# A change to a kernel

A Trainium2 kernel in raw Bass. Each change is traced through the code before it is run; then its result is given, and at the end why.

## The inputs

From the reference program:

~~~python
D_MODEL = 1024
BATCH = 1
SEQ = 512
DEPTH = 1
SSM_EXPAND = 2
D_INNER = SSM_EXPAND * D_MODEL
SSM_HEAD_DIM = 64
SSM_HEADS = D_INNER // SSM_HEAD_DIM
SSM_GROUPS = 8
SSM_HPG = SSM_HEADS // SSM_GROUPS
SSM_STATE = 128
SSM_CONV = 4
SSM_CHUNK = 128
SSM_XBC = D_INNER + 2 * SSM_GROUPS * SSM_STATE
ATT_HEAD_DIM = 64
ATT_HEADS = D_MODEL // ATT_HEAD_DIM
ATT_KV_GROUPS = 4
ATT_HPG = ATT_HEADS // ATT_KV_GROUPS
D_ATT = ATT_HEADS * ATT_HEAD_DIM
CMP_LEN = 32
CMP_STRIDE = 16
CMP_HIDDEN = 256
SEL_BLOCK = 64
SEL_TOPK = 16
WINDOW = 512
Q_BLOCK = 128
ROPE_THETA = 500000.0
ROPE_DIM = ATT_HEAD_DIM // 4
MLP_HIDDEN = 4 * D_MODEL
NORM_EPS = 1e-6
NEG = -1e30
BIG = 1e30
SPLIT_SIZES = (D_INNER, SSM_XBC, SSM_HEADS, D_ATT, 6 * ATT_KV_GROUPS * ATT_HEAD_DIM, 3 * ATT_HEADS, 2 * D_MODEL)
SPLIT_POINTS = tuple(int(v) for v in np.cumsum(SPLIT_SIZES)[:-1])
IN_COLS = sum(SPLIT_SIZES)
kernel_name = 'hybrid_ssd_nsa_gated_block'
~~~

The reference program's inputs, by name, type and shape:

~~~text
x: float32 [1, 512, 1024]
positions: int32 [1, 512]
g_norm_mix: float32 [1, 1024]
w_in: float32 [1, 1024, 10832]
conv_w: float32 [1, 4, 4096]
conv_b: float32 [1, 4096]
dt_bias: float32 [1, 32]
a_log: float32 [1, 32]
d_skip: float32 [1, 32]
g_ssm_norm: float32 [1, 2048]
w_ssm_branch: float32 [1, 2048, 1024]
cmp_pe_k: float32 [1, 32, 64]
cmp_pe_v: float32 [1, 32, 64]
w_cmp_k1: float32 [1, 2048, 256]
w_cmp_k2: float32 [1, 256, 64]
w_cmp_v1: float32 [1, 2048, 256]
w_cmp_v2: float32 [1, 256, 64]
w_attn_branch: float32 [1, 1024, 1024]
w_o: float32 [1, 1024, 1024]
g_norm_mlp: float32 [1, 1024]
w_up: float32 [1, 1024, 4096]
w_down: float32 [1, 4096, 1024]
g_norm_final: float32 [1024]
~~~

## The kernel

This version passes the check below. Parts that the changes do not touch are left out, as marked.

~~~python
from contextlib import ExitStack
import numpy as np
import concourse.bass as bass
from concourse import mybir
F32 = mybir.dt.float32
F32R = mybir.dt.float32r
BF16 = mybir.dt.bfloat16
I32 = mybir.dt.int32
ALU = mybir.AluOpType
ACT = mybir.ActivationFunctionType
AX = mybir.AxisListType
P = 128
S = 512
D = 1024
KT = D // P
NC = S // P
D_INNER = 2048
HEADS = 32
GROUPS = 8
# ... lines 20 to 23 left out
HD = 64
A_HEADS = 16
KVG = 4
# ... lines 27 to 39 left out
C_AG = C_KV + 6 * KVG * HD
C_MIX = C_AG + 3 * A_HEADS
# ... lines 42 to 44 left out
U_SSM = U_Q + 8
U_MIX = U_SSM + 6 * GROUPS
# ... lines 47 to 90 left out
        self.before, self.per = self.n, per
# ... lines 92 to 95 left out
def build(nc, a, out):
    ctx = ExitStack()
    with ctx:
# ... lines 99 to 102 left out
        def sb(name, shape, dt=F32, offset=None):
            size = 4 if dt in (F32, F32R, I32) else 2
            nbytes = (int(np.prod(shape[1:])) * size + 31) // 32 * 32
            where = at[0] if offset is None else offset
            if offset is None:
                at[0] += nbytes
            assert where + nbytes <= 229344, (name, where + nbytes)
            return nc.alloc_sbuf_tensor_at(name, list(shape), dt, offset=where)
# ... lines 111 to 117 left out
        mean_ssm = sb("mean_ssm", [P, P])
# ... lines 119 to 121 left out
        eps_col = sb("eps_col", [P, 8])
# ... lines 123 to 129 left out
        raw = [sb(f"raw{i}", [P, KT * P]) for i in range(2)]
        whi = [sb(f"whi{i}", [P, KT * P], F32R) for i in range(2)]
        wlo = [sb(f"wlo{i}", [P, KT * P], F32R) for i in range(2)]
        h_hi = sb("h_hi", [P, KT, S], F32R)
        h_lo = sb("h_lo", [P, KT, S], F32R)
        o_hi = sb("o_hi", [P, KT, S], F32R)
        o_lo = sb("o_lo", [P, KT, S], F32R)
        region = at[0]
        x_sb = sb("x_sb", [P, NC, D])
        xn = sb("xn", [P, NC, D])
        sq_junk = sb("sq_junk", [P, D])
# ... lines 141 to 147 left out
        kcx = sb("kcx", [P, 2, KVG, S])
        kT = sb("kT", [P, 2, 2, S])
        vtok = sb("vtok", [P, 2, NC, KVG * HD])
        assert at[0] <= region + 2 * 4 * NC * D
        at[0] = region + 2 * 4 * NC * D + 4 * D + 8 * 4 * S + 3 * 4 * S
        w1c = sb("w1c", [P, 2, 16, CMP_HID], offset=at[0] - 0)
        at[0] += 32768
        w2c = sb("w2c", [P, 2, 2, 2, HD])
# ... lines 156 to 160 left out
        cs = sb("cs", [P, 2, NC, 4, 32], offset=rt_at)
        vtmp = sb("vtmp", [P, 2, S])
        cmp_end = at[0]
        at[0] = region + 2 * 4 * NC * D
# ... lines 165 to 171 stand in the diff
        assert at[0] <= region + 2 * 4 * NC * D + 4 * D + 8 * 4 * S
        at[0] = region + 2 * 4 * NC * D + 4 * D + 8 * 4 * S + 3 * 4 * S
        q_s = sb("q_s", [P, 4, S])
        q_r = sb("q_r", [P, 4, S])
# ... lines 176 to 183 left out
        assert at[0] <= region + 2 * 4 * NC * D + 4 * D + 8 * 4 * S + 3 * 4 * S + 32768
        at[0] = region
        y_hi = sb("y_hi", [P, 2 * KT, S], F32R)
        y_lo = sb("y_lo", [P, 2 * KT, S], F32R)
        after_y = at[0]
        grp = sb("grp", [P, 6, S])
        xdt = sb("xdt", [P, NC, HPG * HD])
        xdd_at = at[0]
        xdd = sb("xdd", [P, NC - 1, HPG * HD])
# ... lines 193 to 197 left out
        prev = sb("prev", [P, NC - 1, HPG * HD])
        dtab = sb("dtab", [P, NC - 1, HPG * HD])
# ... lines 200 to 202 left out
        sq = xdt[:].rearrange("p (j c) n -> p j (c n)", j=2)
        rs = btok[:].rearrange("p c n -> p (c n)")
        at[0] = after_y
        m_hi = sb("m_hi", [P, KT, S], F32R)
        m_lo = sb("m_lo", [P, KT, S], F32R)
        sig = sb("sig", [P, 2, S])
        mt = sb("mt", [P, 2, S])
# ... lines 210 to 221 left out
        V_CW, V_CB, V_GMIX, V_GSSM, V_GMLP, V_PE, V_D = 0, 128, 160, 168, 184, 192, 224
        bank = [ctx.enter_context(nc.psum_tensor(f"bank{i}", [P, 512], F32)) for i in range(8)]
# ... lines 224 to 226 left out
        unit_done = sem("unit_done")
# ... lines 228 to 271 left out
        hid_zeroed = sem("hid_zeroed")
        hidr_ready = sem("hidr_ready")
        kvc_summed = sem("kvc_summed")
        kvc_ready = sem("kvc_ready")
# ... lines 276 to 278 left out
        cs_ready = sem("cs_ready")
        cs_read = sem("cs_read")
# ... lines 281 to 316 left out
        eo_ready = sem("eo_ready")
# ... lines 318 to 321 left out
        yln_ready = sem("yln_ready")
# ... lines 323 to 325 left out
        ylo_ready = sem("ylo_ready")
        ssm_steps = sem("ssm_steps")
        mix_sig = sem("mix_sig")
        mix_sum = sem("mix_sum")
        mix_part = sem("mix_part")
        mhi_ready = sem("mhi_ready")
        mlo_ready = sem("mlo_ready")
# ... lines 333 to 350 left out
        w_in = a["w_in"][0]
        def columns(weight, row0, col, width=P):
# ... lines 353 to 357 left out
        def _(sp):
# ... lines 359 to 376 left out
            sp.dma_start(pos_i[:], a["positions"].to_broadcast([P, S])).then_inc(small_loaded, 16)
# ... lines 378 to 382 left out
            load(0, 0, columns(w_in, 0, C_DT))
            load(1, 1, columns(w_in, 0, C_AG))
            for j in range(12):
                load(U_KV + j, j % 2, columns(w_in, 0, C_KV + P * j))
                if j == 1:
                    for i, name in enumerate(("w_cmp_k1", "w_cmp_v1")):
                        sp.dma_start(w1c[:, i], a[name][0].rearrange("(j p) n -> p j n", p=P)).then_inc(cmpw_loaded, 16)
                    for i, name in enumerate(("w_cmp_k2", "w_cmp_v2")):
                        for e in range(2):
                            sp.dma_start(w2c[:, i, :, e, :],
                                         a[name][0].rearrange("(j p) n -> p j n", p=P)).then_inc(cmpw_loaded, 16)
            with sp.Fori(0, 2) as rr:
                for j in range(4):
# ... lines 396 to 398 left out
                    dst = raw[j % 2][:].rearrange("p (k e n) -> p k e n", k=KT, e=2)
                    for e in range(2):
                        head = rr * 2 + ((2 * pp + e) * R + r2)
                        sp.dma_start(dst[:, :, e, :], columns(w_in, 0, head * HD + C_Q, HD)).then_inc(raw_loaded[j % 2], 16)
            with sp.Fori(1, GROUPS + 1) as after:
                for j, (width, col) in enumerate(((256, C_XS), (256, C_XS + P), (P, C_B), (P, C_C),
                                                  (256, C_Z), (256, C_Z + P))):
                    load(after * 6 + (U_SSM - 6 + j), j % 2, columns(w_in, 0, after * width + (col - width)))
# ... lines 407 to 415 stand in the diff
                return weight[bass.ds(row, 2 * P), half * 512:(half + 1) * 512].rearrange("(k p) n -> p k n", p=P)
            for j in range(8):
                load(U_WO + j, j % 2, rows(a["w_o"][0], (j % 4) * 2 * P, j // 4))
                if j == 2:
                    sp.wait_ge(unit_done, U_WO)
                    sp.dma_start(x1[:], a["x"][0].rearrange("(c p) n -> p c n", p=P)).then_inc(x1_loaded, 16)
            with sp.Fori(0, 4) as q:
                for j in range(8):
                    load(q * 16 + (U_MLP + j), j % 2, columns(a["w_up"][0], 0, q * D + j * P))
                for j in range(8):
                    load(q * 16 + (U_MLP + 8 + j), j % 2, rows(a["w_down"][0], q * D + (j % 4) * 2 * P, j // 4))
            sp.wait_ge(unit_done, U_MLP)
            sp.dma_start(gfin[:], a["g_norm_final"].rearrange("(a n) -> a n", a=1).to_broadcast([P, D])).then_inc(gfin_loaded, 16)
# ... lines 429 to 436 left out
        MIX_LANDED = SSM_LANDED + 16 * 3 * GROUPS
# ... lines 438 to 441 left out
        def _(pool):
            nc.gpsimd.memset(ones[:], 1.0).then_inc(ones_set, 1)
            nc.gpsimd.memset(mean_ssm[:], GROUPS / D_INNER).then_inc(ones_set, 1)
            nc.gpsimd.memset(eps_col[:], EPS).then_inc(ones_set, 1)
            with pool.Fori(0, UNITS // 2) as pair:
# ... lines 447 to 451 left out
        def _(act):
            def split(u, slot, landed):
                act.wait_ge(raw_loaded[slot], landed)
                if not (isinstance(u, int) and u < 2):
                    act.wait_ge(unit_done, u - 1)
# ... lines 457 to 478 left out
            act.wait_ge(unit_done, 1)
# ... lines 480 to 485 left out
            nc.scalar.activation(dtw[:, 4, :], dtw[:, 3, :], ACT.Ln).then_inc(dt_log, 1)
            split(3, 1, loaded(3))
            nc.scalar.activation(ag[:], bank[1][0:48, :], ACT.Sigmoid).then_inc(unit_read[1], 1)
            for j in range(12):
# ... lines 490 to 495 left out
                if kind in (3, 5):
                    b = kind // 4
                    act.wait_ge(unit_done, u + 1)
# ... lines 499 to 509 left out
                if j in (6, 10):
                    i = j // 10
                    act.wait_ge(hid_summed, i + 1)
                    act.wait_ge(hid_zeroed, 1)
# ... lines 514 to 516 left out
            with act.Fori(0, 2) as rr:
                for j in range(4):
                    act.wait_ge(unit_done, rr * 4 + (U_Q + j + 1))
                    act.wait_ge(raw_loaded[j % 2], rr * 64 + (KV_LANDED + 64) if j < 2 else rr * 48 + (KV_LANDED + 96))
                    nc.scalar.activation(whi[j % 2][:], raw[j % 2][:], ACT.Copy).then_inc(whi_ready, 1)
                    nc.scalar.activation(q_s[:, j, :], bank[j % 2][:], ACT.Copy,
                                         scale=float(HD) ** -0.5).then_inc(q_copied, 1)
# ... lines 524 to 526 left out
                def exp(n):
# ... lines 528 to 531 left out
                    nc.scalar.activation(prob[n % 3][:, 0:w], score_bank(n)[:, 0:w], ACT.Exp,
                                         bias=nmax[:, n % 4:n % 4 + 1],
                                         accum_out=esum[:, n % 4:n % 4 + 1]).then_inc(exp_ready, 1)
                def high_out(g4):
                    i, g = divmod(g4, KVG)
                    act.wait_ge(pv_done, rr * 64 + (4 * g4 + 4))
                    nc.scalar.activation(o_hi[:, bass.ds(rr + 2 * g, 1), i * P:(i + 1) * P],
# ... lines 539 to 560 left out
                    if n % 4 == 1 and n > 4:
                        high_out(n // 4 - 1)
                high_out(15)
            def split_next(landed, done, slot):
# ... lines 565 to 573 stand in the diff
                    act.wait_ge(yn_ready, g * 2 + (j + 1))
                    nc.scalar.activation(y_hi[:, bass.ds(g * 2 + j, 1), :], yt[:, j:j + 1, :], ACT.Copy).then_inc(yhi_ready, 1)
            def group(g, first):
                def arrive(j):
# ... lines 578 to 580 left out
                def conv_first(j):
                    nc.scalar.activation(grp[:, j, :], bank[j % 2][:], ACT.Identity,
                                         scale=vt[:, bass.ds(tile_of(j) + (V_CW + 3 * 32), 1)],
                                         bias=vt[:, bass.ds(tile_of(j) + V_CB, 1)]).then_inc(conv_begun, 1)
# ... lines 585 to 593 left out
                if not first:
                    norm_tail(g - 1)
# ... lines 596 to 608 left out
                for j in range(2):
                    act.wait_ge(eo_summed, g * 2 + (j + 1))
                    nc.scalar.activation(eo[:, j, :], bank[6 + j][:, P:S], ACT.Exp).then_inc(eo_ready, 1)
                for j in range(2):
                    act.wait_ge(y_gated, g * 2 + (j + 1))
                    nc.scalar.activation(sq[:, j, :], yt[:, j, :], ACT.Square).then_inc(ysq_ready, 1)
# ... lines 615 to 631 stand in the diff
                act.wait_ge(ready, count)
                for c in range(NC):
                    if c:
                        act.wait_ge(n2_sumsq[i], c)
# ... lines 636 to 640 left out
            for k in range(KT):
                act.wait_ge(xn2_turned, k + 1)
                nc.scalar.activation(h_hi[:, k, :], bank[k % 4][:], ACT.Copy,
# ... lines 644 to 656 left out
            with act.Fori(0, 3) as q:
# ... lines 658 to 661 left out
        def _(dve):
# ... lines 663 to 667 left out
            def norm_rstd(src, dst, gate_sem):
                dve.wait_ge(gate_sem, NC)
                V.tensor_scalar(stat[:, 4:8], stat[:, 0:4], 1.0 / D, EPS, ALU.mult, ALU.add).then_inc(ms_ready, 1)
# ... lines 671 to 674 left out
            for c in range(NC):
                V.tensor_scalar(xn[:, c, :], x_sb[:, c, :], stat[:, 12 + c:13 + c], None,
                                ALU.mult).then_inc(xn_ready, 1)
# ... lines 678 to 680 left out
            for k in range(KT):
                dve.wait_ge(hhi_ready, k + 1)
                V.scalar_tensor_tensor(h_lo[:, k, :], bank[3 + k % 4][:], vt[:, V_GMIX + k:V_GMIX + k + 1],
                                       h_hi[:, k, :].bitcast(F32), ALU.mult, ALU.subtract).then_inc(hlo_ready, 1)
# ... lines 685 to 694 left out
            for n, part in enumerate((PI_A, PI_B, PI_C)):
                step.wait()
                step(V.scalar_tensor_tensor(rt[:, n % 2, :], rt[:, 2, :], -part, rt[:, 1 - n % 2, :],
                                            ALU.mult, ALU.add))
            step.wait()
            step(V.tensor_scalar(rt[:, 1, :], rt[:, 0, :], np.pi / 2, None, ALU.add))
# ... lines 701 to 703 left out
            step(V.scalar_tensor_tensor(rt[:, 1, :], rt[:, 2, :], -TWO_PI, rt[:, 1, :], ALU.mult, ALU.add))
# ... lines 705 to 707 left out
            V.tensor_scalar(ropeS[:], ropeS[:], cst[:, K_F + 1:K_F + 2], None, ALU.mult).then_inc(rope_ready, 1)
            dve.wait_ge(unit_done, 1)
            V.tensor_scalar(dtw[:, 0, :], bank[0][0:HEADS, :], small[:, 0:1], None, ALU.add).then_inc(unit_read[0], 1)
            dve.wait_ge(unit_read[0], 1)
            V.scalar_tensor_tensor(dtw[:, 1, :], dtw[:, 0, :], -1.0, dtw[:, 0, :],
                                   ALU.mult, ALU.min).then_inc(dt_neg, 1)
            dve.wait_ge(dt_exp, 2)
            V.tensor_scalar(dtw[:, 3, :], dtw[:, 2, :], 1.0, None, ALU.add).then_inc(dt_one, 1)
# ... lines 716 to 720 left out
            step(V.tensor_tensor(dtw[:, 5, :], dtw[:, 5, :], dtw[:, 6, :], ALU.add))
            dve.wait_ge(dt_log, 1)
            step(V.tensor_tensor(dtw[:, 7, :], dtw[:, 4, :], dtw[:, 6, :], ALU.add))
# ... lines 724 to 726 left out
            step(V.tensor_tensor(dtw[:, 7, :], dtw[:, 7, :], dtw[:, 3, :], ALU.mult))
            step.wait()
            step(V.tensor_tensor(dtw[:, 7, :], dtw[:, 7, :], dtw[:, 2, :], ALU.mult))
            step.wait()
            V.scalar_tensor_tensor(dtw[:, 1, :], dtw[:, 0, :], 0.0, dtw[:, 7, :], ALU.max, ALU.add).then_inc(dt_ready, 1)
            dve.wait_ge(dt_ready, 1)
            V.tensor_scalar(dtw[:, 4, :], dtw[:, 1, :], small[:, 2:3], -1.0, ALU.mult, ALU.mult).then_inc(dt_ready, 1)
# ... lines 734 to 740 stand in the diff
                    V.tensor_scalar(blk[:, jj, 0:KVG * CMP].rearrange("p (g k) -> p g k", g=KVG),
                                    kcx[:, i, :, 2 * jj:2 * jj + 16 * (CMP - 1) + 1:16],
                                    vt[:, V_PE + 16 * i + jj:V_PE + 16 * i + jj + 1], None,
                                    ALU.add).then_inc(blk_ready, 1)
            for j in range(12):
                u = U_KV + j
                kind, pp = divmod(j, 2)
                if kind < 2:
                    dve.wait_ge(unit_done, u + 1)
                    for e in range(2):
                        src = bank[u % 2][e * HD:(e + 1) * HD, :]
                        step(V.tensor_copy(kcx[0:HD, kind, 2 * pp + e, :], src))
                        ins = V.tensor_copy(kcx[HD:P, kind, 2 * pp + e, 0:S - 1], src[:, 1:S])
# ... lines 754 to 757 left out
                elif kind in (2, 4):
                    b = kind // 4
                    dve.wait_ge(unit_done, u + 1)
# ... lines 761 to 767 left out
                    step(V.tensor_tensor(rtmp[:], bank[6 + pp][:], ropeS[:], ALU.mult))
                    step(V.tensor_tensor(kT[:, b, pp, :], kT[:, b, pp, :], ropeC[:], ALU.mult))
                    step.wait()
                    V.tensor_tensor(kT[:, b, pp, :], kT[:, b, pp, :], rtmp[:], ALU.add).then_inc(k_ready, 1)
# ... lines 772 to 777 left out
                if j == 4:
                    dve.wait_ge(dec_ready, 1)
                    step(V.tensor_tensor(dd[:], dtT[:, 0], decs[:, 0], ALU.mult))
                    V.tensor_copy(stri_r[:], stri).then_inc(dta_split, 1)
                    V.tensor_copy(dta_parts[:, 0], dtT[:, 1]).then_inc(dta_split, 1)
                    dve.wait_ge(dta_split, 2)
                    V.tensor_tensor(dta_parts[:, 1], dtT[:, 1], dta_parts[:, 0].bitcast(F32),
# ... lines 785 to 795 stand in the diff
                    V.tensor_copy(hidr[:].rearrange("p h g e k -> p (h g) e k"),
                                  hv.unsqueeze(2).to_broadcast([P, 8, 4, 32])).then_inc(hidr_ready, 1)
                    step(V.tensor_scalar(cbias[:], cmask, -1.0, -NEG, ALU.add, ALU.mult))
            dve.wait_ge(kvc_summed, 2)
            V.tensor_copy(vc[:].rearrange("p g d -> p (g d)"), bank[3][:, 0:256]).then_inc(kvc_ready, 1)
            step.wait()
            with dve.Fori(0, 2) as rr:
                step.loop(rr, 4 * 2 + 4 * 5 + 64)
                for j in range(4):
                    dve.wait_ge(q_swapped, rr * 4 + (j + 1))
                    if j:
                        dve.wait_ge(q_ready, rr * 4 + j)
                    step(V.tensor_tensor(rtmp[:], bank[6 + j % 2][:], ropeS[:], ALU.mult))
                    step(V.tensor_tensor(q_r[:, j, :], q_s[:, j, :], ropeC[:], ALU.mult))
# ... lines 810 to 825 stand in the diff
                    step.wait()
                    V.tensor_tensor(cp[:, 0].rearrange("p (e h) k -> p e h k", e=2), cs[:, :, i],
                                    cst8[:, 3, :].rearrange("p (e h) -> p e h", e=2).unsqueeze(3).to_broadcast([P, 2, 4, 32]),
                                    ALU.subtract).then_inc(cs_centred, 1)
                def cmp_probs(i):
                    dve.wait_ge(cs_exp, rr * NC + (i + 1))
                    step(V.tensor_reduce(cst8[:, 0, :], cp[:, 1], AX.X, ALU.add))
                    step(V.tensor_tensor(cp[:, 0], cp[:, 1], cmask[:, i, :].unsqueeze(1).to_broadcast([P, 8, 32]),
                                         ALU.mult))
# ... lines 835 to 838 left out
                    step(V.tensor_tensor(cst8[:, 2, :].rearrange("p (e m r) -> p e m r", e=2, m=2),
                                         cst8[:, 1, :].rearrange("p (e m r) -> p e m r", e=2, m=2), gates, ALU.mult))
                    step.wait()
                    V.tensor_tensor(cp[:, 2], cp[:, 0], cst8[:, 2, :].unsqueeze(2).to_broadcast([P, 8, 32]),
                                    ALU.mult).then_inc(cp_ready, 1)
# ... lines 844 to 848 left out
                def scale_probs(n):
# ... lines 850 to 855 left out
                    V.tensor_scalar(prob[n % 3][:, 0:w], prob[n % 3][:, 0:w], rsum[:, n % 4:n % 4 + 1],
                                    gate[:, i, bass.ds(rr * 2 + (16 * (br + 1) + g * R + r2), 1)],
                                    ALU.mult, ALU.mult).then_inc(prob_ready, 1)
                def low_out(g4):
                    i, g = divmod(g4, KVG)
                    dve.wait_ge(ohi_ready, rr * 16 + (g4 + 1))
                    where = (slice(None), bass.ds(rr + 2 * g, 1), slice(i * P, (i + 1) * P))
                    V.tensor_tensor(o_lo[where], bank[6 + g % 2][:, 0:P].unsqueeze(1), o_hi[where].bitcast(F32),
# ... lines 864 to 882 left out
            def norm_tail(g):
                dve.wait_ge(y_gated, g * 2 + 2)
                dve.wait_ge(yrs_ready, g + 1)
                for j in range(2):
                    V.scalar_tensor_tensor(yt[:, j, :], yt[:, j, :], vt[:, bass.ds(g * 2 + (V_GSSM + j), 1)], rs,
                                           ALU.mult, ALU.mult).then_inc(yn_ready, 1)
                for j in range(2):
                    where = bass.ds(g * 2 + j, 1)
                    dve.wait_ge(yhi_ready, g * 2 + (j + 1))
                    dve.wait_ge(yn_ready, g * 2 + (j + 1))
                    V.tensor_tensor(y_lo[:, where, :], yt[:, j:j + 1, :], y_hi[:, where, :].bitcast(F32),
                                    ALU.subtract).then_inc(ylo_ready, 1)
            steps = Steps(dve, ssm_steps)
            dve.wait_ge(dta_split, 3)
            def group(g, first):
                steps.n, steps.base = 0, g * 8
                heads = bass.ds(g * HPG, HPG)
                V.tensor_copy(dtab[:].rearrange("p c (h d) -> p c h d", h=HPG),
                              dtT[:, 1, 1:NC, heads].unsqueeze(3).to_broadcast([P, NC - 1, HPG, HD])).then_inc(dtab_ready, 1)
                def seg_operand(c):
                    if c or not first:
                        dve.wait_ge(seg_summed, g * 4 + c)
                    for part, to in enumerate((seg_hi, seg_lo)):
                        V.tensor_tensor(to[:], tri.unsqueeze(1).to_broadcast([P, HPG, P]),
                                        dta_parts[:, part, c, heads].bitcast(F32).unsqueeze(2).to_broadcast([P, HPG, P]),
                                        ALU.mult).then_inc(segr_ready, 1)
# ... lines 909 to 928 left out
                for n in range(2):
                    dve.wait_ge(x_turned, g * 2 + (n + 1))
                    src = bank[2 + n][:].rearrange("p (c h d) -> p c h d", c=2, h=HPG)
                    V.tensor_tensor(xdt[:, 2 * n:2 * n + 2].rearrange("p c (h d) -> p c h d", h=HPG), src,
                                    dtT[:, 0, 2 * n:2 * n + 2, heads].unsqueeze(3).to_broadcast([P, 2, HPG, HD]),
                                    ALU.mult).then_inc(xdt_ready, 1)
                    w = 2 - n
                    V.tensor_tensor(xdd[:, 2 * n:2 * n + w].rearrange("p c (h d) -> p c h d", h=HPG), src[:, 0:w],
                                    dd[:, 2 * n:2 * n + w, heads].unsqueeze(3).to_broadcast([P, w, HPG, HD]),
                                    ALU.mult).then_inc(xdd_ready, 1)
                dve.wait_ge(cb_done, g + 1)
                V.tensor_tensor(cbm[:], bank[5][:].rearrange("p (c l) -> p c l", c=NC),
                                tri.unsqueeze(1).to_broadcast([P, NC, P]), ALU.mult).then_inc(cbm_ready, 1)
                dve.wait_ge(cbm_ready, g + 1)
                for c in range(NC):
                    dve.wait_ge(dec_exp, g * 4 + (c + 1))
                    V.tensor_tensor(mdec[:, c], mdec[:, c], cbm[:, c, :].unsqueeze(1).to_broadcast([P, HPG, P]),
                                    ALU.mult).then_inc(mdec_ready, 1)
                dve.wait_ge(st_done, g + 1)
                V.tensor_copy(prev[:, 0, :], bank[4][:, 0:256]).then_inc(prev_ready, 1)
                for c in range(1, NC - 1):
                    dve.wait_ge(prev_ready, g * 3 + c)
                    steps(V.tensor_tensor(prev[:, c, :].rearrange("p (h d) -> p h d", h=HPG),
                                          prev[:, c - 1, :].rearrange("p (h d) -> p h d", h=HPG),
                                          decs[:, 1, c, heads].unsqueeze(2).to_broadcast([P, HPG, HD]), ALU.mult))
                    steps.wait()
                    V.tensor_tensor(prev[:, c, :], prev[:, c, :], bank[4 + c // 2][:, (c % 2) * 256:(c % 2) * 256 + 256],
                                    ALU.add).then_inc(prev_ready, 1)
                for j in range(2):
                    dve.wait_ge(yd_done, g * 2 + (j + 1))
                    steps(V.scalar_tensor_tensor(yt[:, j, :], grp[:, j, :], vt[:, bass.ds(g * 2 + (V_D + j), 1)],
                                                 bank[2 + j][:], ALU.mult, ALU.add))
                for j in range(2):
                    dve.wait_ge(eo_ready, g * 2 + (j + 1))
                    dve.wait_ge(yo_done, g * 2 + (j + 1))
                    steps(V.tensor_tensor(eo[:, j, :], bank[4 + j][:, P:S], eo[:, j, :], ALU.mult))
                    steps.wait()
                    steps(V.tensor_tensor(yt[:, j, P:S], yt[:, j, P:S], eo[:, j, :], ALU.add))
                    dve.wait_ge(unit_read[j], g + Z_READ)
                    steps.wait()
                    V.tensor_tensor(yt[:, j, :], yt[:, j, :], grp[:, 4 + j, :], ALU.mult).then_inc(y_gated, 1)
                assert steps.n == 8
            group(0, first=True)
            with dve.Fori(1, GROUPS) as g:
                group(g, first=False)
            norm_tail(GROUPS - 1)
# ... lines 975 to 985 stand in the diff
                    dve.wait_ge(mhi_ready, m * 2 + (t + 1))
                    V.tensor_tensor(m_lo[:, where, :], mt[:, 0:1, :], m_hi[:, where, :].bitcast(F32),
                                    ALU.subtract).then_inc(mlo_ready, 1)
            dve.wait_ge(x1_loaded, 16)
            for half in range(2):
                dve.wait_ge(unit_done, U_WO + 4 * half + 4)
                for c in range(NC):
                    cols = slice(half * 512, half * 512 + 512)
                    V.tensor_tensor(x1[:, c, cols], bank[4 * half + c][:], x1[:, c, cols], ALU.add).then_inc(x1_ready, 1)
            def norm_rstd2(i):
                dve.wait_ge(n2_sumsq[i], NC)
                V.tensor_scalar(stat2[:, i, 4:8], stat2[:, i, 0:4], 1.0 / D, EPS, ALU.mult, ALU.add).then_inc(n2_ms[i], 1)
# ... lines 998 to 1001 left out
            for c in range(NC):
                V.tensor_scalar(xn2[:, c, :], x1[:, c, :], stat2[:, 0, 12 + c:13 + c], None, ALU.mult).then_inc(xn2_ready, 1)
            for k in range(KT):
                dve.wait_ge(h2hi_ready, k + 1)
                V.scalar_tensor_tensor(h_lo[:, k, :], bank[k % 4][:], vt[:, V_GMLP + k:V_GMLP + k + 1],
                                       h_hi[:, k, :].bitcast(F32), ALU.mult, ALU.subtract).then_inc(h2lo_ready, 1)
            dve.sem_inc(down_added, 4)
            with dve.Fori(0, 4) as q:
                for j in range(9):
                    if j < 8:
# ... lines 1012 to 1014 left out
                        V.tensor_tensor(uf[:, j % 2, :], rel[:, j % 2, :], rel[:, j % 2, :], ALU.mult).then_inc(uf_ready, 1)
# ... lines 1016 to 1019 left out
                for half in range(2):
                    cols = slice(half * 512, half * 512 + 512)
                    for c in (2, 3, 0, 1):
                        dve.wait_ge(unit_done, q * 16 + (U_MLP + 8 + 4 * half + 4))
                        V.tensor_tensor(x1[:, c, cols], bank[4 * (1 - half) + c][:], x1[:, c, cols],
                                        ALU.add).then_inc(down_added, 1)
            norm_rstd2(1)
            dve.wait_ge(gfin_loaded, 16)
            for c in range(NC):
                V.scalar_tensor_tensor(xn2[:, c, :], x1[:, c, :], stat2[:, 1, 12 + c:13 + c], gfin[:],
                                       ALU.mult, ALU.mult).then_inc(out_ready, 1)
        @block.tensor
        def _(pe):
            T = nc.tensor
            def unit(u, slot, read=None):
# ... lines 1035 to 1045 left out
                mm.then_inc(unit_done, 1)
# ... lines 1047 to 1061 left out
            pe.wait_ge(hlo_ready, KT)
            unit(0, 0)
            unit(1, 1)
            def swap(src, bank_to, signal):
                T.matmul(bank_to[:], perm, src, start=True, stop=True).then_inc(signal, 1)
# ... lines 1067 to 1080 left out
            def hidden(i):
# ... lines 1082 to 1084 left out
                for half in range(2):
                    for jj in range(16):
                        if half == 0:
                            pe.wait_ge(blk_ready, 16 * i + jj + 1)
                        mm = T.matmul(bank[2 + i][:, half * P:(half + 1) * P].rearrange("p (g k) -> p g k", k=32)[:, :, 0:CMP],
                                      w1c[:, i, jj, half * P:(half + 1) * P],
                                      blk[:, jj, 0:KVG * CMP].rearrange("p (g k) -> p g k", k=CMP),
                                      start=(jj == 0), stop=(jj == 15))
                mm.then_inc(hid_summed, 1)
            for j in range(12):
                u = U_KV + j
                unit(u, u % 2, u // 2)
                if j == 1:
                    pe.wait_ge(dt_ready, 2)
                    pe.wait_ge(vec_ready, 1)
                    for i, row in enumerate((1, 4)):
                        for c in range(NC):
                            n = (i * NC + c) * HEADS
                            mm = T.transpose(bank[2][:, n:n + HEADS], dtw[:, row, c * P:(c + 1) * P],
                                             ident[0:HEADS, 0:HEADS])
                    mm.then_inc(dt_turned, 1)
                if j == 2:
                    pe.wait_ge(unit_read[1], 1)
                    for c in range(NC):
                        mm = T.transpose(bank[4][:, c * 48:(c + 1) * 48], ag[:, c * P:(c + 1) * P],
# ... lines 1110 to 1114 left out
                    T.matmul(bank[3][:, 0:P], stri, dta, start=True, stop=True)
                    T.matmul(bank[3][:, P:2 * P], ones[:], dta, start=True, stop=True).then_inc(dec_summed, 1)
# ... lines 1117 to 1122 left out
                if j == 7:
                    pe.wait_ge(hid_ready, 1)
                    for half in range(2):
                        mm = T.matmul(bank[2][:, 0:P], w2c[:, 0, half].rearrange("p e d -> p (e d)"),
                                      hid[:, 0, half].rearrange("p g k -> p (g k)"), start=(half == 0), stop=(half == 1))
                    mm.then_inc(kvc_summed, 1)
                if j == 11:
# ... lines 1130 to 1137 stand in the diff
            pe.wait_ge(v_ready, 4)
            with pe.Fori(0, 2) as rr:
                for j in range(4):
                    u = rr * 4 + (U_Q + j)
# ... lines 1142 to 1147 left out
                    if j:
                        if j == 3:
                            pe.wait_ge(q_ready, rr * 4 + 1)
                        pe.wait_ge(q_copied, rr * 4 + j)
                        swap(q_s[:, j - 1, :], bank[6 + (j - 1) % 2], q_swapped)
                pe.wait_ge(q_ready, rr * 4 + 2)
# ... lines 1154 to 1168 stand in the diff
                        pe.wait_ge(pcT_ready, rr * NC + i)
                    for t in range(2):
                        mm = T.transpose(bank[0][:, t * P:(t + 1) * P],
                                         cp[:, 2, 4 * t:4 * t + 4, :].rearrange("p h k -> p (h k)"), ident)
                    mm.then_inc(cp_turned, 1)
                def scores(n):
# ... lines 1175 to 1177 left out
                    rows = slice(e * HD, (e + 1) * HD)
# ... lines 1179 to 1181 left out
                    T.matmul(to[:, 0:(i + 1) * P], q_r[rows, 2 * pp + r2, i * P:(i + 1) * P],
                             kT[rows, br, pp, 0:(i + 1) * P], start=True, stop=True)
                    T.matmul(to[:, i * P:(i + 1) * P], ident_bf[:], causal_bf[:],
                             start=False, stop=True, skip_group_check=True).then_inc(s_ready, 1)
                def turn(n):
# ... lines 1187 to 1189 left out
                    for t in range(n // 16 + 1):
                        mm = T.transpose(bank[4 + n % 2][:, t * P:(t + 1) * P], prob[n % 3][:, t * P:(t + 1) * P], ident)
                    mm.then_inc(prob_turned, 1)
                def weigh(n):
                    i, b = divmod(n, 16)
                    g, r2, br = b // 4, b // 2 % 2, b % 2
                    to = bank[6 + g % 2][r2 * HD:(r2 + 1) * HD, 0:P]
                    if b % 4 == 0 and n >= 8:
                        pe.wait_ge(olo_ready, rr * 16 + (n // 4 - 1))
                    if br == 1:
                        pe.wait_ge(pcT_ready, rr * NC + (i + 1))
                        t, m = g % 2, g // 2 * 2 + r2
                        rows = slice(32 * m, 32 * m + 32)
                        T.matmul(to, vc[rows, g, :], pcT[i % 2][rows, t, :], start=False, stop=False)
                    pe.wait_ge(pT_ready, rr * 64 + (n + 1))
                    for t in range(i + 1):
                        mm = T.matmul(to, vtok[:, br, t, g * HD:(g + 1) * HD], pT[n % 2][:, t * P:(t + 1) * P],
                                      start=(br == 0 and t == 0), stop=(br == 1 and t == i))
                    mm.then_inc(pv_done, 1)
                cmp_scores()
                pe.wait_ge(q_ready, rr * 4 + 4)
# ... lines 1211 to 1217 stand in the diff
                    turn(n)
                    if n:
                        weigh(n - 1)
                    if n == 1:
                        cmp_turn(0)
                    if n % 16 == 11 and n < 48:
# ... lines 1224 to 1233 stand in the diff
                    if j < 2:
                        pe.wait_ge(unit_read[j], g + Z_READ - 1)
                    else:
                        pe.wait_ge(conv_summed, g * 4 + (j - 1))
                    unit(g * 6 + (U_SSM + j), j % 2)
                def seg(c):
# ... lines 1240 to 1242 left out
                    elif not first:
                        pe.wait_ge(eo_ready, g * 2 - 1 + c)
                    for part in (seg_hi, seg_lo):
                        mm = T.matmul(bank[6 + c % 2][:], stri_r[:], part[:].rearrange("p h l -> p (h l)"),
# ... lines 1247 to 1250 left out
                if not first:
                    norm_sum(g - 1)
# ... lines 1253 to 1256 left out
                if not first:
                    pe.wait_ge(yrs_ready, g)
                pe.wait_ge(conv_ready, g * 4 + 2)
                for n in range(2):
                    for c in range(2 * n, 2 * n + 2):
                        for j in range(2):
                            mm = T.transpose(bank[2 + n][:, (c % 2) * 256 + j * P:(c % 2) * 256 + (j + 1) * P],
# ... lines 1264 to 1266 left out
                for c in range(NC):
                    mm = T.transpose(bank[4][:, c * P:(c + 1) * P], grp[:, 2, c * P:(c + 1) * P], ident)
                mm.then_inc(b_turned, 1)
                pe.wait_ge(conv_ready, g * 4 + 4)
                for c in range(NC):
                    tok = slice(c * P, (c + 1) * P)
                    mm = T.matmul(bank[5][:, tok], grp[:, 2, tok], grp[:, 3, tok], start=True, stop=True)
# ... lines 1274 to 1278 left out
                for c in range(NC - 1):
                    mm = T.matmul(bank[4 + c // 2][:, (c % 2) * 256:(c % 2) * 256 + 256], btok[:, c, :], xdd[:, c, :],
# ... lines 1281 to 1283 left out
                for j in range(2):
                    for c in range(NC):
                        for e in range(2):
                            h = 2 * j + e
                            mm = T.matmul(bank[2 + j][e * HD:(e + 1) * HD, c * P:(c + 1) * P],
                                          xdt[:, c, h * HD:(h + 1) * HD], mdec[:, c, h, :], start=True, stop=True)
                    mm.then_inc(yd_done, 1)
                for j in range(2):
                    for c in range(1, NC):
                        mm = T.matmul(bank[6 + j][:, c * P:(c + 1) * P], dtab[:, c - 1, j * P:(j + 1) * P], tri,
# ... lines 1294 to 1296 left out
                for j in range(2):
                    for c in range(1, NC):
                        mm = T.matmul(bank[4 + j][:, c * P:(c + 1) * P], prev[:, c - 1, j * P:(j + 1) * P],
                                      grp[:, 3, c * P:(c + 1) * P], start=True, stop=True)
                    mm.then_inc(yo_done, 1)
# ... lines 1302 to 1308 stand in the diff
                    for n, part in enumerate((hi, lo)):
                        T.matmul(to[:], whi[slot][:, k * P:(k + 1) * P], part[:, k0 + k, :],
                                 start=(start and k == 0 and n == 0), stop=False)
                pe.wait_ge(wlo_ready, u + 1)
                for k in range(KT):
                    mm = T.matmul(to[:], wlo[slot][:, k * P:(k + 1) * P], hi[:, k0 + k, :],
                                  start=False, stop=(stop and k == KT - 1))
                mm.then_inc(unit_done, 1)
            def product_rows(u, slot, banks, hi, lo, k0, start, stop):
                pe.wait_ge(whi_ready, u + 1)
                for c in range(NC):
                    tok = slice(c * P, (c + 1) * P)
                    for k in range(2):
                        for n, part in enumerate((hi, lo)):
                            T.matmul(banks[c][:], part[:, k0 + k, tok], whi[slot][:, k * 512:(k + 1) * 512],
                                     start=(start and k == 0 and n == 0), stop=False)
                pe.wait_ge(wlo_ready, u + 1)
                for c in range(NC):
                    tok = slice(c * P, (c + 1) * P)
                    for k in range(2):
# ... lines 1329 to 1349 stand in the diff
                if k == 0:
                    pe.wait_ge(xn2_ready, NC)
                if k >= 4:
                    pe.wait_ge(h2lo_ready, k - 3)
                for c in range(NC):
                    mm = T.transpose(bank[k % 4][:, c * P:(c + 1) * P], xn2[:, c, k * P:(k + 1) * P], ident)
                mm.then_inc(xn2_turned, 1)
            pe.wait_ge(h2lo_ready, KT)
            with pe.Fori(0, 4) as q:
                for j in range(8):
# ... lines 1360 to 1363 left out
                    product(q * 16 + (U_MLP + j), j % 2, bank[2 + j % 2], h_hi, h_lo, 0, True, True)
                for j in range(8):
                    half, kb = divmod(j, 4)
                    if kb == 0 and half == 1:
                        pe.wait_ge(relu_ready, q * 8 + 8)
                        pe.wait_ge(down_added, q * 8 + 4)
                    pe.wait_ge(ulo_ready, q * 8 + (2 * kb + 2))
                    mm = product_rows(q * 16 + (U_MLP + 8 + j), j % 2, bank[4 * (1 - half):4 * (1 - half) + 4],
                                      u_hi, u_lo, 2 * kb, kb == 0, kb == 3)
                    mm.then_inc(unit_done, 1)
def kernel(**inputs):
# ... lines 1375 to 1385 left out
    out = nc.dram_tensor("out", (1, S, D), F32, kind="ExternalOutput").ap()
# ... lines 1387 to 1389 left out
~~~

## The check

Each version is built for the chip and then run in the instruction-level simulator with its race detector on. The run must end, and the outputs must be finite and agree with the reference within bounds. A version can fail by a data race, a semaphore race, a deadlock, NaN or inf, wrong values, a read of memory that it has not written, or a refusal by the build. The simulator fills memory that was never written with NaN and refuses most reads of bytes that still belong to an earlier tile.

## Change 1, to the kernel above

~~~diff
--- before.py
+++ after.py
@@ -165,7 +165,7 @@
         blk = sb("blk", [P, 16, P])
         hid = sb("hid", [P, 2, 2, KVG, 32])
         hidr = sb("hidr", [P, 2, KVG, 4, 32])
-        kc = sb("kc", [P, 2, P])
+        kc = sb("kc", [P, KVG, 32])
         vc = sb("vc", [P, KVG, HD])
         cbias = sb("cbias", [P, NC, 32])
         rtmp = sb("rtmp", [P, S])
@@ -407,9 +407,9 @@
             with sp.Fori(0, 4) as m:
                 for t in range(2):
                     col = m * 256 + t * P
-                    for i, (weight, row0, c0) in enumerate(((a["w_ssm_branch"][0], 0, 0), (a["w_ssm_branch"][0], D, 0),
-                                                            (w_in, 0, C_MIX), (a["w_attn_branch"][0], 0, 0),
-                                                            (w_in, 0, C_MIX + D))):
+                    for i, (weight, row0, c0) in enumerate(((w_in, 0, C_MIX), (w_in, 0, C_MIX + D),
+                                                            (a["w_attn_branch"][0], 0, 0),
+                                                            (a["w_ssm_branch"][0], 0, 0), (a["w_ssm_branch"][0], D, 0))):
                         j = 5 * t + i
                         load(m * 10 + (U_MIX + j), j % 2, columns(weight, row0, col + c0))
             def rows(weight, row, half):
@@ -565,9 +565,9 @@
                 act.wait_ge(unit_done, done)
                 act.wait_ge(raw_loaded[slot], landed)
                 nc.scalar.activation(whi[slot][:], raw[slot][:], ACT.Copy).then_inc(whi_ready, 1)
-            def norm_tail(g):
+            def norm_tail(g, sums=2):
                 act.wait_ge(yms_done, g + 1)
-                nc.scalar.activation(rs, bank[2][:], ACT.Ln, bias=eps_col[:, 0:1]).then_inc(yln_ready, 1)
+                nc.scalar.activation(rs, bank[sums][:], ACT.Ln, bias=eps_col[:, 0:1]).then_inc(yln_ready, 1)
                 act.wait_ge(yln_ready, g + 1)
                 nc.scalar.activation(rs, rs, ACT.Exp, scale=-0.5).then_inc(yrs_ready, 1)
                 for j in range(2):
@@ -615,17 +615,20 @@
             group(0, first=True)
             with act.Fori(1, GROUPS) as g:
                 group(g, first=False)
-            norm_tail(GROUPS - 1)
-            with act.Fori(0, 4) as m:
+            def mix(m, first):
                 for t in range(2):
                     for i in range(5):
                         j = 5 * t + i
                         split_next(m * 80 + (MIX_LANDED + 16 * (j // 2 + 1)), m * 10 + (U_MIX + j + 1), j % 2)
-                        if i in (2, 4):
-                            nc.scalar.activation(sig[:, i // 2 - 1, :], bank[4 * t + (1 if i == 2 else 3)][:],
-                                                 ACT.Sigmoid).then_inc(mix_sig, 1)
+                        if i < 2:
+                            nc.scalar.activation(sig[:, i, :], bank[4 * t + i][:], ACT.Sigmoid).then_inc(mix_sig, 1)
+                        if first and j == 1:
+                            norm_tail(GROUPS - 1, sums=6)
                     act.wait_ge(mix_sum, m * 2 + (t + 1))
                     nc.scalar.activation(m_hi[:, bass.ds(m * 2 + t, 1), :], mt[:, 0:1, :], ACT.Copy).then_inc(mhi_ready, 1)
+            mix(0, first=True)
+            with act.Fori(1, 4) as m:
+                mix(m, first=False)
             for j in range(8):
                 split_next(WO_LANDED + 16 * (j // 2 + 1), U_WO + j + 1, j % 2)
             def norm_squares2(i, ready, count):
@@ -734,7 +737,6 @@
             def blocks(i):
                 if i == 0:
                     V.memset(hid[:], 0.0).then_inc(hid_zeroed, 1)
-                    V.memset(kc[:], 0.0).then_inc(hid_zeroed, 1)
                 else:
                     dve.wait_ge(hid_summed, 1)
                 for jj in range(16):
@@ -785,11 +787,7 @@
                                     ALU.subtract).then_inc(dta_split, 1)
                 if j == 8:
                     dve.wait_ge(kvc_summed, 1)
-                    dve.wait_ge(hid_zeroed, 2)
-                    for e in range(2):
-                        V.tensor_copy(kc[e * HD:(e + 1) * HD, :, 32 * e:32 * e + 32],
-                                      bank[2][e * HD:(e + 1) * HD, 0:P].rearrange("p (m e k) -> p m e k", m=2, e=2)[:, :, e],
-                                      ).then_inc(kvc_ready, 1)
+                    V.tensor_copy(kc[:].rearrange("p g k -> p (g k)"), bank[2][:, 0:P]).then_inc(kvc_ready, 1)
                 if j == 10:
                     dve.wait_ge(hid_ready, 2)
                     hv = hid[:, 1].rearrange("p h g k -> p (h g) k")
@@ -810,16 +808,13 @@
                     step.wait()
                     V.tensor_tensor(q_r[:, j, :], q_r[:, j, :], rtmp[:], ALU.add).then_inc(q_ready, 1)
                 def cmp_read():
-                    for half in range(2):
-                        tiles = slice(2 * half, 2 * half + 2)
-                        dve.wait_ge(cs_ready, rr * 2 + (half + 1))
-                        for e in range(2):
-                            V.tensor_tensor(cs[:, e, tiles],
-                                            bank[half][:].rearrange("p (i h e k) -> p i h e k", i=2, e=2, k=32)[:, :, :, e],
-                                            cbias[:, tiles].unsqueeze(2).to_broadcast([P, 2, 4, 32]),
-                                            ALU.add).then_inc(cs_read, 1)
+                    for e in range(2):
+                        dve.wait_ge(cs_ready, rr * 2 + (e + 1))
+                        V.tensor_tensor(cs[:, e], bank[e][:].rearrange("p (i h k) -> p i h k", i=NC, k=32),
+                                        cbias[:].unsqueeze(2).to_broadcast([P, NC, 4, 32]),
+                                        ALU.add).then_inc(cs_read, 1)
                 def cmp_centre(i):
-                    dve.wait_ge(cs_read, rr * 4 + 4)
+                    dve.wait_ge(cs_read, rr * 2 + 2)
                     if i:
                         dve.wait_ge(cp_turned, rr * NC + i)
                     step(V.tensor_reduce(cst8[:, 3, :].rearrange("p (e h) -> p e h", e=2), cs[:, :, i], AX.X, ALU.max))
@@ -975,11 +970,11 @@
             dve.sem_inc(mlo_ready, 2)
             with dve.Fori(0, 4) as m:
                 for t in range(2):
-                    for i in range(2):
-                        dve.wait_ge(mix_sig, m * 4 + (2 * t + i + 1))
-                        if i == 0:
-                            dve.wait_ge(mlo_ready, m * 2 + (t + 2))
-                        V.tensor_tensor(mt[:, i, :], bank[4 * t + 2 * i][:], sig[:, i, :], ALU.mult).then_inc(mix_part, 1)
+                    dve.wait_ge(mix_sig, m * 4 + (2 * t + 2))
+                    dve.wait_ge(mlo_ready, m * 2 + (t + 2))
+                    for i, done in ((1, 3), (0, 5)):
+                        dve.wait_ge(unit_done, m * 10 + (U_MIX + 5 * t + done))
+                        V.tensor_tensor(mt[:, i, :], bank[4 * t + 3 - i][:], sig[:, i, :], ALU.mult).then_inc(mix_part, 1)
                     dve.wait_ge(mix_part, m * 4 + (2 * t + 2))
                     V.tensor_tensor(mt[:, 0, :], mt[:, 0, :], mt[:, 1, :], ALU.add).then_inc(mix_sum, 1)
                     where = bass.ds(m * 2 + t, 1)
@@ -1130,8 +1125,8 @@
                     pe.wait_ge(hidr_ready, 1)
                     for g in range(KVG):
                         for half in range(2):
-                            mm = T.matmul(bank[3][:, g * HD:(g + 2) * HD], hidr[:, half, g].rearrange("p e k -> p (e k)"),
-                                          w2c[:, 1, half].rearrange("p e d -> p (e d)"),
+                            mm = T.matmul(bank[3][:, g * HD:(g + 1) * HD], hidr[:, half, g].rearrange("p e k -> p (e k)"),
+                                          w2c[:, 1, half, 0, :],
                                           start=(half == 0), stop=(half == 1))
                     mm.then_inc(kvc_summed, 1)
             turn_v(1, 1)
@@ -1154,15 +1149,15 @@
                 pe.wait_ge(q_copied, rr * 4 + 4)
                 swap(q_s[:, 3, :], bank[7], q_swapped)
                 def cmp_scores():
-                    pe.wait_ge(kvc_ready, 3)
-                    for i in range(NC):
-                        for m in range(4):
-                            n = (i % 2 * 4 + m) * 64
-                            w = min(P, S - n)
-                            mm = T.matmul(bank[i // 2][:, n:n + w], q_s[:, m, i * P:(i + 1) * P],
-                                          kc[:, m // 2, 0:w], start=True, stop=True)
-                        if i % 2:
-                            mm.then_inc(cs_ready, 1)
+                    pe.wait_ge(kvc_ready, 2)
+                    for e in range(2):
+                        rows = slice(e * HD, (e + 1) * HD)
+                        for i in range(NC):
+                            for m in range(4):
+                                n = (i * 4 + m) * 32
+                                mm = T.matmul(bank[e][:, n:n + 32], q_s[rows, m, i * P:(i + 1) * P],
+                                              kc[rows, m // 2 * 2 + e, :], start=True, stop=True)
+                        mm.then_inc(cs_ready, 1)
                 def cmp_turn(i):
                     pe.wait_ge(cp_ready, rr * NC + (i + 1))
                     if i:
@@ -1211,7 +1206,7 @@
                 pe.wait_ge(k_ready, 4)
                 scores(0)
                 scores(1)
-                pe.wait_ge(cs_read, rr * 4 + 4)
+                pe.wait_ge(cs_read, rr * 2 + 2)
                 for n in range(64):
                     if n + 2 < 64:
                         scores(n + 2)
@@ -1224,10 +1219,10 @@
                         cmp_turn(n // 16 + 1)
                 weigh(63)
                 pe.wait_ge(olo_ready, rr * 16 + 16)
-            def norm_sum(g):
+            def norm_sum(g, sums=2):
                 for j in range(2):
                     pe.wait_ge(ysq_ready, g * 2 + (j + 1))
-                    mm = T.matmul(bank[2][:], mean_ssm[:], sq[:, j, :], start=(j == 0), stop=(j == 1))
+                    mm = T.matmul(bank[sums][:], mean_ssm[:], sq[:, j, :], start=(j == 0), stop=(j == 1))
                 mm.then_inc(yms_done, 1)
             def group(g, first):
                 def group_unit(j):
@@ -1302,7 +1297,6 @@
             group(0, first=True)
             with pe.Fori(1, GROUPS) as g:
                 group(g, first=False)
-            norm_sum(GROUPS - 1)
             def product(u, slot, to, hi, lo, k0, start, stop):
                 pe.wait_ge(whi_ready, u + 1)
                 for k in range(KT):
@@ -1329,21 +1323,30 @@
                         mm = T.matmul(banks[c][:], hi[:, k0 + k, tok], wlo[slot][:, k * 512:(k + 1) * 512],
                                       start=False, stop=(stop and k == 1))
                 return mm
-            pe.wait_ge(ylo_ready, 2 * GROUPS)
+            def mix(m, first):
+                for t in range(2):
+                    pe.wait_ge(mlo_ready, m * 2 + (t + 1))
+                    for i, (hi, lo, k0, start, stop) in enumerate((
+                            (h_hi, h_lo, 0, True, True), (h_hi, h_lo, 0, True, True), (o_hi, o_lo, 0, True, True),
+                            (y_hi, y_lo, 0, True, False), (y_hi, y_lo, KT, False, True))):
+                        j = 5 * t + i
+                        if first and j == 3:
+                            pe.wait_ge(ylo_ready, 2 * GROUPS)
+                        product(m * 10 + (U_MIX + j), j % 2, bank[4 * t + min(i, 3)], hi, lo, k0, start, stop)
+                        if first and j == 0:
+                            pe.wait_ge(eo_ready, 2 * GROUPS)
+                            norm_sum(GROUPS - 1, sums=6)
             pe.wait_ge(unit_read[0], U_Q // 2 + GROUPS)
             pe.wait_ge(unit_read[1], U_Q // 2 + GROUPS)
-            with pe.Fori(0, 4) as m:
-                for t in range(2):
-                    pe.wait_ge(mlo_ready, m * 2 + (t + 1))
-                    for i, (b, hi, lo, k0, start, stop) in enumerate((
-                            (0, y_hi, y_lo, 0, True, False), (0, y_hi, y_lo, KT, False, True),
-                            (1, h_hi, h_lo, 0, True, True), (2, o_hi, o_lo, 0, True, True),
-                            (3, h_hi, h_lo, 0, True, True))):
-                        j = 5 * t + i
-                        product(m * 10 + (U_MIX + j), j % 2, bank[4 * t + b], hi, lo, k0, start, stop)
-            pe.wait_ge(mlo_ready, KT + 2)
+            mix(0, first=True)
+            with pe.Fori(1, 4) as m:
+                mix(m, first=False)
             for j in range(8):
                 half, kb = divmod(j, 4)
+                if kb == 3 and half == 0:
+                    pe.wait_ge(mlo_ready, KT + 2)
+                elif kb == 0 and half == 0:
+                    pe.wait_ge(mlo_ready, KT + 1)
                 mm = product_rows(U_WO + j, j % 2, bank[4 * half:4 * half + 4], m_hi, m_lo, 2 * kb, kb == 0, kb == 3)
                 mm.then_inc(unit_done, 1)
             for k in range(KT):
~~~

### Trace

1. Hunks in order.
- `kc` goes from [P,2,P] to [P,KVG,32].
- The SP mix loads are reordered to C_MIX, C_MIX+D, attn, ssm rows 0, ssm rows D.
- ACT `norm_tail` gains `sums`.
- The ACT mix loop becomes `mix(m, first)`: sigmoids at i=0,1, and `norm_tail(7, sums=6)` moves inside, after j==1.
- The `kc` memset and its `hid_zeroed` increment are removed. The `kc` copy becomes one instruction with one `kvc_ready` increment.
- `cmp_read` runs per e, so `cs_read` rises 2 per rr.
- The DVE mix uses banks 4t+3-i and waits on `unit_done`.
- The PE value product is 64 columns wide. `cmp_scores` takes 64 rows per e into bank[e]. The `cs_read` wait becomes rr*2+2.
- PE `norm_sum` gains `sums`. The call after the groups is removed and placed inside `mix(0)`, and the waits on `ylo_ready` and `mlo_ready` move.

2. Does every byte of the new `kc` get written? The copy takes `bank[2][:, 0:P]`, 128 columns, onto 4*32 = 128 elements over all partitions. The product at j==7 writes exactly those columns as (g k), with w2c duplicated over e, so both row halves hold every g. The removed memset covered only the zero blocks of the old layout. Column k=31 comes from `hid`, which `V.memset(hid[:], 0.0)` clears. The copy closes it.

3. Are the heads right? The old copy put g = 2m+e in rows e. The new code reads `kc[rows, m // 2 * 2 + e, :]`, so for m=3, e=1 g is 3, as before. The output column is (i*4+m)*32: the first is 0 and the last is 480, ending at 512, one full bank. `cs[:, e]` is [P,NC,4,32] and the rearrange gives (i h k) = 4,4,32. Values agree.

4. Row tiles: e=0 works on rows 0-63 into bank 0, and e=1 on rows 64-127 into bank 1. The Trainium skill (PSUM page) warns against two row tiles in one bank at once. Here the banks differ, and both operands start at the same partition.

5. Counts. `kvc_ready` is one from `kc` and one from `vc`, and PE waits for 2. `cs_ready` gives 2 per rr; for rr=1 the waits are 3 and 4. `cs_read` reaches 2, then 4; the waits in `cmp_centre` and on PE are rr*2+2. `hid_zeroed` now reaches 1, and the ACT wait is for 1. All are met.

6. Value product: for g=0..3 the output is `bank[3][:, g*64:(g+1)*64]`, columns 0..255, with `w2c[:, 1, half, 0, :]` of [P,64] and lhsT of 128 columns. `vc` reads columns 0:256. The old second half was overwritten by the next g or unread, so nothing is lost.

7. Mix arithmetic. Units i=0..4 go to banks 4t, 4t+1, 4t+2, 4t+3, 4t+3. `sig[0]` comes from bank 4t (C_MIX), and mt[0] is bank 4t+3 (ssm) times sig[0]. mt[1] is bank 4t+2 (attn) times sig[1]. The waits U_MIX+5t+3 and +5 are the completions of i=2 and i=4. Load order matches product order. Each `split_next` waits for unit j's completion before the sigmoid on its bank, so that read is ordered.

8. Start of mix on PE, m=0, t=0. The groups end, the two `unit_read` waits pass on counts made inside the groups, then `mix(0, first=True)` issues `pe.wait_ge(mlo_ready, m * 2 + (t + 1))`, a wait for 1. Who provides the first increment? The listed increments are the `m_lo` subtraction inside the DVE mix loop and `dve.sem_inc(mlo_ready, 2)`. The latter is old line 975, directly after DVE's `norm_tail(GROUPS - 1)`.

9. Can DVE reach line 975? Its `norm_tail(7)` waits on `y_gated` 16, which the groups supply, then `dve.wait_ge(yrs_ready, g + 1)`, a wait for 8. Groups 1 to 7 run the ACT tail only for g-1 = 0..6, giving 7. The eighth increment must come from ACT `norm_tail(7, sums=6)`.

10. Can ACT reach that? In `mix(0)` it first runs `split_next` for j=0, waiting for `unit_done` U_MIX+1, which is PE's first mix product. Even past that, its `act.wait_ge(yms_done, g + 1)` wants 8. PE has made 7, because the call after the groups was deleted. The eighth stands in `if first and j == 0: ... norm_sum(GROUPS - 1, sums=6)`, after `product` of j=0.

11. The cycle: PE stands at `mlo_ready` ≥ 1 with the value 0. The increment sits behind DVE's wait for `yrs_ready` 8. That needs ACT's tail, which needs `yms_done` 8 and unit U_MIX done. Both lie behind PE's own wait. In the old code `norm_sum(GROUPS - 1)` ran on PE before any mix wait, so DVE could advance. Could the increment overtake the DVE wait? It is issued by the same DVE stream after that wait, and a stalled stream does not run later instructions. No timing changes this.

12. Remaining places. `norm_sum` into bank 6 waits for `eo_ready` 16 and `ysq_ready` 16. The latter follows the y_gated chain, which has also read banks 2, 3, 4 and 5. `sig` is now written before the last tail. It lies 32 KiB past `after_y`, where group buffers such as `yt` or `btok` (as `rs`) may lie; those allocation lines are left out, so an overlap cannot be decided. It would only be met after the stall. On PE the wo waits: kb 0 needs `mlo_ready` 9, i.e. 7 tiles, covering k 0,1; kb 3 needs 10, all eight tiles, covering 6,7. Both are satisfied in time.

13. Weighing: the compression changes close. The three-engine cycle at the entry to `mix(0)` is met on every schedule, before any sigmoid write into possibly aliased space. An uncertain overlap of `sig` ranks behind it. The forecast is that the run stops with PE, ACT and DVE waiting on each other after group 7.

Verdict before the run: it deadlocks (chance of passing: 4 in 100).

### Result

The version deadlocked.

~~~text
DeadlockException: Deadlock detected!
simulate(): machine quiescent with 8 timeline(s) still parked — deadlock:
  Core 0: DVE waits for ACT, ACT waits for PE, PE waits for DVE.
  The program has branches, so an instruction said to be still to come may never run.
  Core 0: DVE is stuck at I-4071 (TensorScalarPtr, kernel.py:882): yrs_ready (Sem204) is 7 and must be >= 8. ACT I-1672 (Activation, kernel.py:572) would add 1, but comes 10 instructions after I-1662, where ACT is stuck.
  Core 0: ACT is stuck at I-1662 (EventSemaphore, just before kernel.py:567): unit_done (Sem104) is 70 and must be >= 71. PE I-6562 (Matmult, kernel.py:1308) would add 1, but comes 24 instructions after I-6537, where PE is stuck; 43 more instructions would add to it.
  Core 0: PE is stuck at I-6537 (EventSemaphore, just before kernel.py:1304): mlo_ready (Sem213) is 0 and must be >= 1. DVE I-4079 (EventSemaphore, just after kernel.py:888) would add 2, but comes 6 instructions after I-4071, where DVE is stuck; 2 more instructions would add to it.
  Core 0: SP is stuck at I-7875 (FusedRegOps, just before kernel.py:382): wlo_ready (Sem103) is 72 and must be >= 73. PL I-608 (TensorTensor, kernel.py:449) adds 1 on each pass of its loop, and PL is stuck in that loop at I-608; 1 more instruction would add to it.
  Core 0: PL is stuck at I-608 (TensorTensor, kernel.py:449): whi_ready (Sem102) is 72 and must be >= 73. ACT I-1663 (Activation, kernel.py:567) would add 1, but comes 1 instruction after I-1662, wh
~~~

## Trying a fix

Steps 8 to 11 name this fault: `mlo_ready` is 0 for PE's wait of 1, DVE wants `yrs_ready` 8 at 7, and ACT wants `unit_done` 71 at 70. The two initial credits must precede DVE's last `norm_tail`; moving them there keeps every wait.

~~~diff
--- before.py
+++ after.py
@@ -967,6 +967,6 @@
             with dve.Fori(1, GROUPS) as g:
                 group(g, first=False)
+            dve.sem_inc(mlo_ready, 2)
             norm_tail(GROUPS - 1)
-            dve.sem_inc(mlo_ready, 2)
             with dve.Fori(0, 4) as m:
                 for t in range(2):
~~~

PE then gets its credits before DVE waits for `yrs_ready` 8, so product 0, `norm_sum`, the ACT tail and `ylo_ready` 16 follow in turn. Bank reuse stays covered by `unit_read`, `eo_ready`, `ysq_ready` and `ylo_ready`; the later `mlo_ready` counts are unchanged. The remaining risk is the early write of `sig`, which may overlap a live group buffer such as `yt` in left-out allocation lines. That is possible but less likely than a pass. Chance of passing: 77 in 100.

The patched version passed the check.

The run confirms that the credits release the cycle and that the new mix order then finishes with values in bounds. The patch cures the fault: it adds no wait and gives up neither an overlap nor a part of the change. The patched version was not run on a chip. The forecast's doubt about `sig` rested on left-out allocation lines; the check raised nothing there, but no run tested that placement alone.

## Why change 1 failed

The deciding rule comes from the code and the message: an engine stopped at a wait does not reach an increment later in its own stream, even an initial credit.

Before the change, DVE had the same order. It was protected by PE's `norm_sum(GROUPS - 1)` and ACT's `norm_tail(GROUPS - 1)`, both placed before any mix unit.

A chip would hang too (not run); the Trainium skill's page on debugging hangs names unsatisfiable semaphore waits as a cause.

The trace in hindsight. The trace's forecast of a deadlock was right, and steps 8 to 11 decided it.

Step 2 has one false aside: the removed memset "covered only the zero blocks". `V.memset(kc[:], 0.0)` wrote all 256 columns of the old `kc`; only the zero blocks depended on it. The conclusion there stands.

Step 12 left the overlap of `sig` open because allocation lines are left out. The patched version keeps those `sig` writes before the last tail, and the check raised nothing there. So no harmful overlap showed in the simulator; whether the bytes overlap stays undecided from the printed lines.

To carry over. When final work on one engine is moved behind the first wait of the next phase, follow the increments that this wait needs, initial credits included, back through every engine. If one that it cannot do without stands behind a wait that the moved work must satisfy, the phase cannot start.
